# A change to a kernel

A Trainium2 kernel in raw Bass. Each change is traced through the code before it is run; then its result is given, and at the end why.

## The inputs

From the reference program:

~~~python
D_MODEL = 2048
BATCH = 1
SEQ = 256
DEPTH = 1
CHUNK = 64
N_META = 16
MIX_WIDTH = D_MODEL
LRU_WIDTH = MIX_WIDTH // 2
LRU_BLOCKS = 8
LRU_BLOCK_W = LRU_WIDTH // LRU_BLOCKS
CONV_W = 4
LRU_C = 8.0
ATT_HEADS = 8
ATT_QK_DIM = (MIX_WIDTH - LRU_WIDTH) // (2 * ATT_HEADS)
ATT_V_DIM = 2 * ATT_QK_DIM
ATT_WIDTH = ATT_HEADS * ATT_V_DIM
QK_WIDTH = ATT_HEADS * 2 * ATT_QK_DIM
IN_PROJ_WIDTH = 2 * LRU_WIDTH + 2 * QK_WIDTH + ATT_WIDTH
Q_BLOCK = 128
N_GROUPS = 4
EXPERTS_PER_GROUP = 4
N_EXPERTS = N_GROUPS * EXPERTS_PER_GROUP
TOP_K_INNER = 2
D_EXPERT = 512
RMS_EPS = 1e-6
kernel_name = "hybrid_rglru_diffattn_hmoe_block"
_drawn_inputs = setup_inputs
def setup_inputs(seed: int = 0) -> dict:
    key = jax.random.key(seed)
    ks = jax.random.split(key, 28)
    f32 = jnp.float32
    def nrm(k, shape, scale):
        return jax.random.normal(k, shape, f32) * scale
    rad = jax.random.uniform(ks[10], (DEPTH, LRU_WIDTH), f32, 0.9, 0.999)
    s = rad ** (1.0 / LRU_C)
    lru_a_param = jnp.log(s) - jnp.log1p(-s)
    return {
        "x": nrm(ks[0], (BATCH, SEQ, D_MODEL), 1.0),
        "meta_tokens": nrm(ks[1], (N_META, D_MODEL), 1.0),
        "norm1_g": 1.0 + nrm(ks[2], (DEPTH, D_MODEL), 0.02),
        "w_in": nrm(ks[3], (DEPTH, D_MODEL, IN_PROJ_WIDTH), D_MODEL ** -0.5),
        "conv_w": nrm(ks[4], (DEPTH, CONV_W, LRU_WIDTH), CONV_W ** -0.5),
        "conv_b": nrm(ks[5], (DEPTH, LRU_WIDTH), 0.02),
        "gate_a_w": nrm(ks[6], (DEPTH, LRU_BLOCKS, LRU_BLOCK_W, LRU_BLOCK_W), LRU_BLOCK_W ** -0.5),
        "gate_a_b": nrm(ks[7], (DEPTH, LRU_WIDTH), 0.02),
        "gate_x_w": nrm(ks[8], (DEPTH, LRU_BLOCKS, LRU_BLOCK_W, LRU_BLOCK_W), LRU_BLOCK_W ** -0.5),
        "gate_x_b": nrm(ks[9], (DEPTH, LRU_WIDTH), 0.02),
        "lru_a_param": lru_a_param,
        "lambda_q1": nrm(ks[11], (DEPTH, ATT_QK_DIM), 0.1),
        "lambda_k1": nrm(ks[12], (DEPTH, ATT_QK_DIM), 0.1),
        "lambda_q2": nrm(ks[13], (DEPTH, ATT_QK_DIM), 0.1),
        "lambda_k2": nrm(ks[14], (DEPTH, ATT_QK_DIM), 0.1),
        "subln_g": 1.0 + nrm(ks[15], (DEPTH, ATT_V_DIM), 0.02),
        "w_out": nrm(ks[16], (DEPTH, MIX_WIDTH, D_MODEL), MIX_WIDTH ** -0.5),
        "norm2_g": 1.0 + nrm(ks[17], (DEPTH, D_MODEL), 0.02),
        "router_g_w": nrm(ks[18], (DEPTH, D_MODEL, N_GROUPS), D_MODEL ** -0.5),
        "router_g_b": nrm(ks[19], (DEPTH, N_GROUPS), 0.01),
        "router_e_w": nrm(ks[20], (DEPTH, D_MODEL, N_EXPERTS), D_MODEL ** -0.5),
        "router_e_b": nrm(ks[21], (DEPTH, N_EXPERTS), 0.01),
        "exp_w_gate": nrm(ks[22], (DEPTH, N_EXPERTS, D_MODEL, D_EXPERT), D_MODEL ** -0.5),
        "exp_w_up": nrm(ks[23], (DEPTH, N_EXPERTS, D_MODEL, D_EXPERT), D_MODEL ** -0.5),
        "exp_w_down": nrm(ks[24], (DEPTH, N_EXPERTS, D_EXPERT, D_MODEL), D_EXPERT ** -0.5),
        "final_norm_g": 1.0 + nrm(ks[25], (D_MODEL,), 0.02),
    }
def setup_inputs(seed=0):
    import zlib
    import numpy as np
    out = dict(_drawn_inputs(seed))
    spreads = {}
    factors = {'gate_a_b': 8.0,
     'gate_x_b': 8.0,
     'subln_g': 3.583,
     'norm2_g': 3.93,
     'router_g_b': 8.0,
     'router_e_b': 8.0,
     'final_norm_g': 2.721}
    for name, (base, spread) in spreads.items():
        noise = np.random.default_rng([zlib.crc32(name.encode()), seed]).standard_normal(out[name].shape)
        drawn = base * np.exp(spread * noise) if base else spread * noise
        out[name] = __import__('jax').numpy.asarray(drawn.astype(out[name].dtype))
    for name, factor in factors.items():
        out[name] = (out[name] * factor).astype(out[name].dtype)
    return out
~~~

## The kernel

This version passes the check below. Parts that the changes do not touch are left out, as marked.

~~~python
from contextlib import ExitStack
import concourse.bass as bass
from concourse import mybir
P = 128
D = 2048
KC = D // P
TX = 256
NM = 16
T = NM + TX
NT = TX // P
HEADS = 8
DH = 64
# ... lines 13 to 16 left out
NG, EPG = 4, 4
NE = NG * EPG
F = 512
# ... lines 20 to 28 stand in the diff
BIG = 4096.0
# ... lines 30 to 32 left out
N_QKV = 3 * HEADS
N_LRU = 2 * LB
N_OUT = D // P
LRU0 = N_QKV
OUT0 = N_QKV + N_LRU
N_CHUNKS = OUT0 + N_OUT
QKV_RING = 3
RING = 4
F32 = mybir.dt.float32
F32R = mybir.dt.float32r
I32 = mybir.dt.int32
# ... lines 44 to 49 left out
def ds(start, size):
    return bass.ds(start, size)
class Steps:
    def __init__(self, eng, sem):
        self.eng, self.sem, self.base, self.k = eng, sem, 0, 0
    def mark(self, ins):
        self.k += 1
        ins.then_inc(self.sem, 1)
    def wait(self):
        self.eng.wait_ge(self.sem, self.base + self.k)
    def done(self, ins):
        self.mark(ins)
        self.wait()
    def begin(self, base):
        self.base, self.k = base, 0
def looped(eng, steps, first, count, body, per_body, ticks=None):
    start = steps.base + steps.k
    with eng.Fori(first, first + count) as i:
        steps.begin((i - first) * per_body + start)
        body(i)
        assert steps.k == per_body, (steps.k, per_body)
    steps.begin(start + count * per_body)
def at_least(eng, sem, value):
    if isinstance(value, int) and value <= 0:
        return
    eng.wait_ge(sem, value)
def build(nc, x, meta_tokens, norm1_g, w_in, conv_w, conv_b, gate_a_w, gate_a_b, gate_x_w, gate_x_b,
# ... lines 77 to 79 left out
    with ExitStack() as ctx:
        ctx.enter_context(nc.allow_non_contiguous_dma("small parameter loads"))
        def sem(name):
            return ctx.enter_context(nc.semaphore(name))
        base = [(nc.sbuf_base + 31) // 32 * 32]
# ... lines 85 to 87 left out
        def place(name, shape, dt, offset=None):
            n = 4
            for s in shape[1:]:
                n *= s
            n = (n + 31) // 32 * 32
            if offset is None:
                offset = base[0]
                base[0] += n
                assert base[0] <= limit, (name, base[0], limit)
            return nc.alloc_sbuf_tensor_at(name, shape, dt, offset=offset), offset, offset + n
        def region(start, end, *parts):
            o = start
            got = []
            for name, shape, dt in parts:
                t, _, o = place(name, shape, dt, o)
                got.append(t)
            assert o <= end, (parts[-1][0], o, end)
            return got
# ... lines 106 to 112 stand in the diff
        for s in range(RING):
            t, o, _ = place(f"raw{s}", [P, KC, P], F32)
            raw.append(t)
            w_lo.append(place(f"w_lo{s}", [P, KC, P], F32R, o)[0])
            w_hi.append(place(f"w_hi{s}", [P, KC, P], F32R)[0])
# ... lines 118 to 137 stand in the diff
            WREG, WREG_END, ("xt_hi", [P, KC, T], F32R), ("xt_lo", [P, KC, T], F32R),
# ... lines 139 to 148 left out
        def small(name, shape, dt=F32):
            return place(name, shape, dt)[0]
        ident = small("ident", [P, P])
        ltri = small("ltri", [P, P])
# ... lines 153 to 183 stand in the diff
        w_out_rows = w_out[0].rearrange("(c p) n -> p c n", p=P)
        wg_rows = exp_w_gate[0].rearrange("e (p c) f -> e p (c f)", c=KC)
        wu_rows = exp_w_up[0].rearrange("e (p c) f -> e p (c f)", c=KC)
        wd_rows = exp_w_down[0].rearrange("e (c p) d -> e c p d", p=P)
        x_in = [sem(f"x_in{i}") for i in range(3)]
        params_in = sem("params_in")
        misc_in = sem("misc_in")
        gates_in = [sem(f"gates_in{i}") for i in range(2)]
        raw_in = [sem(f"raw_in{i}") for i in range(RING)]
        slot_in = [sem(f"slot_in{i}") for i in range(SLOTS)]
        fgain_in, y_in, out_done = sem("fgain_in"), sem("y_in"), sem("out_done")
        carried = sem("carried")
        consts_ready, act_step, dve_step, pool_step = sem("consts_ready"), sem("act_step"), sem("dve_step"), sem("pool_step")
# ... lines 197 to 201 left out
        hi_ready, lo_ready, chunk_done, acc_out = sem("hi_ready"), sem("lo_ready"), sem("chunk_done"), sem("acc_out")
# ... lines 203 to 212 left out
        gelu_in, gelu_th, gelu_ready = sem("gelu_in"), sem("gelu_th"), sem("gelu_ready")
# ... lines 214 to 228 stand in the diff
        y_half = sem("y_half")
# ... lines 230 to 238 left out
        def apart(eng):
            eng.sem_inc(carried, 1)
# ... lines 241 to 245 left out
        HRS, YSQ, YRS = 36, 38, 40
# ... lines 247 to 255 left out
        def _(sp_e):
# ... lines 257 to 260 left out
            def load_qkv(h, j, first=False):
                n = 3 * h + j
                if not is0(h):
                    eng.wait_ge(chunk_done, n - QKV_RING + 1)
                eng.dma_start(raw[j][:, :, :], qkv_src(h, j)).then_inc(raw_in[j], 16)
            for j in range(3):
                load_qkv(0, j)
                if j == 0:
                    for r, src in ((ROW_G1, norm1_g[0].rearrange("(c p) -> c p", p=P)),
# ... lines 270 to 275 left out
                                   (ROW_SG, subln_g)):
# ... lines 277 to 283 stand in the diff
            eng.dma_start(rb[:, NG:], router_e_b.partition_broadcast(P)).then_inc(misc_in, 16)
# ... lines 285 to 287 left out
            def load_lru(i):
                for s in range(RING):
                    if is0(i):
                        if s < QKV_RING:
                            eng.wait_ge(chunk_done, LRU0 - QKV_RING + s + 1)
                    else:
                        eng.wait_ge(chunk_done, LRU0 + RING * i + s - RING + 1)
# ... lines 295 to 306 left out
            def load_out(m, s):
# ... lines 308 to 332 stand in the diff
            def load_unit(k, e):
                for s in range(PARTS):
                    eng.wait_ge(part_used, PARTS * k + s - SLOTS + 1)
                    load_part(e, s)
# ... lines 337 to 343 stand in the diff
                    load_unit(k, e)
            eng.wait_ge(scattered, 16 * units)
            apart(eng)
            eng.dma_start(fgain[:, :], final_norm_g.partition_broadcast(P)).then_inc(fgain_in, 16)
            yr = y_dram.rearrange("(k t p) d -> p k t d", p=P, t=NT)
            for t in range(NT):
                eng.dma_start(y_rows[:, :, t, :], yr[:, :, t, :]).then_inc(y_in, 16)
# ... lines 351 to 355 left out
        def _(eng):
            step = Steps(eng, pool_step)
            step.done(eng.memset(ident[:, :], 0.0))
            eng.affine_select(out=ident[:, :], in_=ident[:, :], compare_op=ALU.not_equal, fill=1.0, base=0,
                              pattern=[[-1, P]], channel_multiplier=1).then_inc(consts_ready, 1)
            step.done(eng.memset(ones[:, :], 1.0))
            step.mark(eng.affine_select(out=ltri[:, :], in_=ones[:, :], compare_op=ALU.is_gt, fill=0.0, base=0,
# ... lines 363 to 369 stand in the diff
            step.mark(eng.iota(first_no[:, :], [[C, TX // C - 1], [0, NE]], base=C - int(BIG), channel_multiplier=0,
# ... lines 371 to 418 left out
            def keep(m, b):
                eng.wait_ge(h_ready, m + 1)
                eng.tensor_copy(h_res[:, :, ds(m * P, P)], h_s[b][:, :, :]).then_inc(h_kept, 1)
            with eng.Fori(0, N_OUT // 2) as i:
                for b in range(2):
                    keep(2 * i + b, b)
# ... lines 425 to 430 stand in the diff
                eng.wait_ge(y_ready, k)
                apart(eng)
                eng.indirect_dma_start(out=y_dram[:, :], out_offset=bass.IndirectOffsetOnAxis(ap=idx_i[:, 0:1], axis=0),
                                       in_=y_e[:, :], in_offset=None, bounds_check=2 * TX - 1, oob_is_err=False)\
                   .then_inc(scattered, 16)
            def m_low(k, s):
                eng.wait_ge(m_hi_ready, PARTS * k + s + 1)
                n = s % SLOTS
# ... lines 439 to 454 stand in the diff
            scatter(units)
# ... lines 456 to 459 left out
        def _(eng):
            step = Steps(eng, act_step)
            for t in range(NT):
                eng.wait_ge(x_in[t], 16)
                step.mark(eng.activation(junk[:, :], h_res[:, t, :], ACT.Square, accum_out=stat[:, SQ + t:SQ + t + 1]))
                step.wait()
# ... lines 466 to 468 left out
            def hi(n, s, use):
                eng.wait_ge(raw_in[s], 16 * use)
                eng.activation(w_hi[s][:, :, :], raw[s][:, :, :], ACT.Copy).then_inc(hi_ready, 1)
# ... lines 472 to 474 left out
            for c in range(KC):
                eng.wait_ge(xt_turned, c + 1)
                eng.activation(xt_hi[:, c, :], ps[:, 3 + c % 4, 0:T], ACT.Copy,
                               scale=col[:, ROW_G1 + c:ROW_G1 + c + 1]).then_inc(xt_hi_ready, 1)
# ... lines 479 to 568 left out
            def project(i, s, last=False):
                m = RING * i + s
                n = OUT0 + m
                eng.wait_ge(chunk_done, n + 1)
                at_least(eng, o_back, m - 1)
                eng.activation(o_t[s % 2][:, :], ps[:, s % 2, 0:TX], ACT.Copy).then_inc(acc_out, 1)
# ... lines 575 to 585 left out
            for s in range(RING):
                project(N_OUT // RING - 1, s, last=True)
            h_squares(N_OUT - 1, 1)
# ... lines 589 to 596 stand in the diff
            eng.activation(rt[:, 10, :, 1:2], rt[:, 10, :, 0:1], ACT.Exp).then_inc(rt_exp, 1)
            def m_high(k, *parts):
                for s in parts:
                    eng.wait_ge(slot_in[s % SLOTS], 16 * (PARTS // SLOTS * k + s // SLOTS + 1))
                    eng.activation(m_hi[s % SLOTS][:, :], m_raw[s % SLOTS][:, :], ACT.Copy).then_inc(m_hi_ready, 1)
            def y_copy(k, before=None):
                eng.wait_ge(part_used, PARTS * k)
                if not (isinstance(k, int) and k == 1):
# ... lines 605 to 645 stand in the diff
                               accum_out=stat[:, YSQ + t:YSQ + t + 1]).then_inc(y_sq, 1)
        @block.vector
        def _(eng):
# ... lines 649 to 654 left out
            step.wait()
# ... lines 656 to 669 left out
            for c in range(KC):
                eng.wait_ge(xt_hi_ready, c + 1)
                eng.wait_ge(cols_ready, 1)
                eng.scalar_tensor_tensor(out=xt_lo[:, c, :], in0=ps[:, 3 + c % 4, 0:T],
                                         scalar=col[:, ROW_G1 + c:ROW_G1 + c + 1],
                                         in1=xt_hi[:, c, :].bitcast(F32), op0=ALU.mult, op1=ALU.subtract)\
                   .then_inc(xt_lo_ready, 1)
            lo(1, 1)
# ... lines 678 to 684 stand in the diff
            step.done(eng.tensor_scalar(negb[:, 0:2 * LB], col[:, ROW_BA:ROW_BA + 2 * LB], -1.0, None, ALU.mult))
# ... lines 686 to 892 left out
            step.wait()
# ... lines 894 to 898 left out
            step.wait()
# ... lines 900 to 904 left out
            rank = rt[:, 19, :, :]
# ... lines 906 to 937 stand in the diff
                    eng.wait_ge(m_hi_ready, PARTS * k + s + 1)
                    eng.tensor_tensor(m_lo[n][:, :], m_raw[n][:, :], m_hi[n][:, :].bitcast(F32), ALU.subtract)\
                       .then_inc(m_lo_dve, 1)
            def y_add(k):
# ... lines 942 to 952 stand in the diff
            step.done(eng.tensor_tensor(rt[:, 17, :, 3:4], rt[:, 17, :, 1:2], rt[:, 17, :, 2:3], ALU.mult))
# ... lines 954 to 957 left out
            n_over = (TX // C - 1) * NE
            flags, upto, unit_of, junk_w, none = (w[:, j * n_over:(j + 1) * n_over] for j in range(5))
            totals = w[:, 5 * n_over:5 * n_over + NE]
            step.done(eng.tensor_copy(totals, ps[:, 4, 0:NE]))
            def further_units():
# ... lines 963 to 965 left out
                step.mark(eng.memset(none, 0.0))
                step.wait()
# ... lines 968 to 1027 stand in the diff
                eng.wait_ge(y_half, t + 1)
# ... lines 1029 to 1040 left out
        def _(eng):
            eng.wait_ge(consts_ready, 1)
            eng.wait_ge(params_in, 16 * 8)
            eng.transpose(ps[:, 7, 0:N_ROWS], params[0:N_ROWS, :], ident[0:N_ROWS, 0:N_ROWS]).then_inc(params_turned, 1)
            eng.wait_ge(xn_ready, 3)
            for c in range(KC):
                if c >= 4:
                    eng.wait_ge(xt_lo_ready, c - 3)
                cs = slice(c * P, (c + 1) * P)
# ... lines 1050 to 1190 left out
            eng.matmul(ps[:, 3, NE:2 * NE], ones[:, :], m0, start=True, stop=False)
# ... lines 1192 to 1208 stand in the diff
                else:
                    done = sum(1 for q in range(s) if q not in POOL_PARTS)
                    eng.wait_ge(m_lo_dve, LO_DVE * k + done + 1)
            def hidden(k, acc, parts):
# ... lines 1213 to 1220 stand in the diff
                    ins.then_inc(part_used, 1)
            def turn(k, j):
                for f in range(FC):
                    ins = eng.matmul(ps[:, 2, (j * FC + f) * C:(j * FC + f + 1) * C], gu_sb[:, j, f * P:(f + 1) * P],
# ... lines 1225 to 1265 stand in the diff
    return nc
# ... lines 1267 to 1270 left out
def kernel(**inputs):
# ... lines 1272 to 1276 left out
    for name in _INS:
        a = np.ascontiguousarray(inputs[name])
        arrays[f"in_{name}"] = a
        args.append(nc.dram_tensor(f"in_{name}", a.shape, mybir.dt.from_np(a.dtype), kind="ExternalInput").ap())
# ... lines 1281 to 1284 left out
~~~

## The check

Each version is built for the chip and then run in the instruction-level simulator with its race detector on. The run must end, and the outputs must be finite and agree with the reference within bounds. A version can fail by a data race, a semaphore race, a deadlock, NaN or inf, wrong values, a read of memory that it has not written, or a refusal by the build. The simulator fills memory that was never written with NaN and refuses most reads of bytes that still belong to an earlier tile. The race detector takes semaphore waits and drains, with what follows from them, as order. Queue order serves between TensorE's matmuls and transposes, except in the row-tile case below; on another engine it does not order a compute instruction's write after an earlier compute instruction's read, whatever the distance. It also counts as data races, when nothing orders them, two engines on one PSUM bank and 32-partition quadrant, reads included; two matmuls from different row tiles of one tiling mode into one bank and quadrant; and two Pool instructions in which different Q7 cores both read or both write the same 16 partitions, the cores being counted from each operand's start partition. A wait on an engine's compute instruction covers its earlier compute instructions. Most reads of SBUF or PSUM bytes last written under another tensor's name are refused, padding included.

## Change 1, to the kernel above

~~~diff
--- before.py
+++ after.py
@@ -20,9 +20,11 @@
 FC = F // P
 C = 64
 MORE = 2 * TX // C
-SLOTS = 6
-PARTS = 12
-POOL_PARTS = (3, 7, 11)
+N_TAB = MORE + 2
+SLOTS = 12
+PARTS = 24
+PW = 2 * F
+POOL_PARTS = (2, 6, 10, 14, 18, 22)
 LO_DVE = PARTS - len(POOL_PARTS)
 EPS = 1e-6
 LAM_INIT = 0.8 - 0.6
@@ -106,7 +108,8 @@
         h_res, _, _ = place("h_res", [P, NT, D], F32)
         mix_hi, MIX, _ = place("mix_hi", [P, KC, TX], F32R)
         mix_lo, _, MIX_END = place("mix_lo", [P, KC, TX], F32R)
-        hn_hi, hn_lo = region(MIX, MIX_END, ("hn_hi", [P, NT, KC, P], F32R), ("hn_lo", [P, NT, KC, P], F32R))
+        x_g, x_s, x_hl, y_e = region(MIX, MIX_END, ("x_g", [C, D], F32), ("x_s", [P, D], F32R),
+                                     ("x_hl", [P, KC, 2, C], F32R), ("y_e", [C, D], F32))
         xn, metan, junk = region(MIX, MIX_END, ("xn", [P, NT, D], F32), ("metan", [NM, D], F32), ("junk", [P, D], F32))
         STAGE = base[0]
         raw, w_lo, w_hi = [], [], []
@@ -118,20 +121,18 @@
         STAGE_END = base[0]
         WREG = base[0]
         m_raw, m_lo, m_hi = [], [], []
-        for n in range(SLOTS - 1):
-            t, o, _ = place(f"m_raw{n}", [P, D], F32)
+        SLOT_BYTES = 4 * PW
+        for n in range(SLOTS):
+            here = None if n < SLOTS - 2 else STAGE + 2 * SLOT_BYTES * (n - (SLOTS - 2))
+            t, o, _ = place(f"m_raw{n}", [P, PW], F32, here)
             m_raw.append(t)
-            m_lo.append(place(f"m_lo{n}", [P, D], F32R, o)[0])
-            m_hi.append(place(f"m_hi{n}", [P, D], F32R)[0])
+            m_lo.append(place(f"m_lo{n}", [P, PW], F32R, o)[0])
+            m_hi.append(place(f"m_hi{n}", [P, PW], F32R, None if here is None else here + SLOT_BYTES)[0])
         WREG_END = base[0]
-        SLOT_BYTES = 4 * D
-        m_raw.append(place("m_raw5", [P, D], F32, STAGE)[0])
-        m_lo.append(place("m_lo5", [P, D], F32R, STAGE)[0])
-        m_hi.append(place("m_hi5", [P, D], F32R, STAGE + SLOT_BYTES)[0])
-        (x_f, x_hl, gu_sb, e_rec, h_f, h_hl, sel, y_e, rt) = region(
-            STAGE + 2 * SLOT_BYTES, STAGE_END, ("x_f", [P, KC, C], F32), ("x_hl", [P, KC, 2, C], F32R),
-            ("gu_sb", [P, 2, F], F32), ("e_rec", [P, FC, C], F32), ("h_f", [P, FC, C], F32),
-            ("h_hl", [P, FC, 2, C], F32R), ("sel", [P, NT, C], F32R), ("y_e", [C, D], F32),
+        g2b, hn_rows, gu_sb, th, h_f, h_hl, sel, ident_r, rt = region(
+            STAGE + 4 * SLOT_BYTES, STAGE_END, ("g2b", [P, D], F32), ("hn_rows", [P, NT, KC, P], F32),
+            ("gu_sb", [P, 2, F], F32), ("th", [P, FC, C], F32), ("h_f", [P, FC, C], F32),
+            ("h_hl", [P, FC, 2, C], F32R), ("sel", [P, NT, C], F32), ("ident_r", [P, P], F32R),
             ("rt", [P, 20, NT, NE], F32))
         (xt_hi, xt_lo, q_t, k_t, v_t, v_tm, v_meta, s_sb, a_sb, at_x, at_m, o_sb, u_pad, yg_t, xc, e_ri, r_ri, a_t, tg,
          lr1, lr2, lr3, gl1, gl2, hs_t, g_w, lru_f, mix_f) = region(
@@ -153,31 +154,33 @@
         ones = small("ones", [P, P])
         params = small("params", [P, P])
         col = small("col", [P, N_ROWS])
-        g2e = small("g2e", [P, KC])
         lam_in = small("lam_in", [P, 4, DH])
         bias = small("bias", [P, SW])
         rw = small("rw", [P, KC, NG + NE])
         rb = small("rb", [P, NG + NE])
         slot_no = small("slot_no", [P, C])
         pair = small("pair", [P, C])
-        row_col = small("row_col", [P, NT])
+        row_col = small("row_col", [P, NT, 2])
         expert_no = small("expert_no", [P, (TX // C - 1) * NE])
         first_no = small("first_no", [P, (TX // C - 1) * NE])
-        unit_no = small("unit_no", [P, MORE + 1])
-        tab = small("tab", [P, 2, MORE + 1])
-        tab_i = small("tab_i", [P, MORE + 3], I32)
+        unit_no = small("unit_no", [P, N_TAB])
+        tab = small("tab", [P, 2, N_TAB])
+        tab_i = small("tab_i", [P, N_TAB + 2], I32)
         stat = small("stat", [P, 96])
         negb = small("negb", [P, 3 * LB])
         sp = small("sp", [P, 8, LB])
         o_t = [small(f"o_t{i}", [P, TX]) for i in range(2)]
-        idx_f = small("idx_f", [C, 1])
+        idx_n = small("idx_n", [C, 1], I32)
+        idx_m = small("idx_m", [C, 1], I32)
         idx_i = small("idx_i", [C, 1], I32)
+        idx_g = small("idx_g", [C, 1], I32)
         h_s = [small(f"h_s{i}", [P, NT, P]) for i in range(2)]
         h_tt = [small(f"h_t{i}", [P, TX]) for i in range(2)]
         sg = small("sg", [P, 1])
         junk_a = small("junk_a", [P, NT, P])
         ps = ctx.enter_context(nc.psum_tensor("ps", [P, 8, 512], F32))
         y_dram = nc.dram_tensor("expert_rows", [2 * TX, D], F32, kind="Internal").ap()
+        hn_dram = nc.dram_tensor("normed_rows", [TX, D], F32, kind="Internal").ap()
         x_rows = x.rearrange("b (t p) d -> p (b t) d", p=P)
         out_rows = out.rearrange("b (t p) d -> p (b t) d", p=P)
         w_in_rows = w_in[0].rearrange("(c p) n -> p c n", p=P)
@@ -214,15 +217,18 @@
         o_back, h_ready, h_kept, h_turned, h_t_ready, logits_done = (
             sem("o_back"), sem("h_ready"), sem("h_kept"), sem("h_turned"), sem("h_t_ready"), sem("logits_done"))
         h_sq = sem("h_sq")
-        h_ms, h_rstd, hn_hi_ready, hn_lo_ready = sem("h_ms"), sem("h_rstd"), sem("hn_hi_ready"), sem("hn_lo_ready")
+        h_ms, h_rstd, hn_scaled, hn_ready, hn_out, g2b_in = (
+            sem("h_ms"), sem("h_rstd"), sem("hn_scaled"), sem("hn_ready"), sem("hn_out"), sem("g2b_in"))
+        ident_r_ready = sem("ident_r_ready")
         rt_max, rt_exp = sem("rt_max"), sem("rt_exp")
         members, ranks_done, sel_ready, tab_ready = (
             sem("members"), sem("ranks_done"), sem("sel_ready"), sem("tab_ready"))
         m_hi_ready, m_lo_dve, m_lo_pool = sem("m_hi_ready"), sem("m_lo_dve"), sem("m_lo_pool")
-        part_used, gathered, listed, x_f_ready, x_hi_ready, x_ready = (
-            sem("part_used"), sem("gathered"), sem("listed"), sem("x_f_ready"), sem("x_hi_ready"), sem("x_ready"))
-        g_copied, u_copied, g_turned, u_turned, e_neg_ready = (
-            sem("g_copied"), sem("u_copied"), sem("g_turned"), sem("u_turned"), sem("e_neg_ready"))
+        part_used, gathered, listed, x_hi_ready, x_lo_ready = (
+            sem("part_used"), sem("gathered"), sem("listed"), sem("x_hi_ready"), sem("x_lo_ready"))
+        x_turned, x_even, x_odd = sem("x_turned"), sem("x_even"), sem("x_odd")
+        g_copied, u_copied, g_turned, u_turned, th_ready = (
+            sem("g_copied"), sem("u_copied"), sem("g_turned"), sem("u_turned"), sem("th_ready"))
         h_f_ready, h_hi_ready, h_ready_e, idx_next, idx_ready = (
             sem("h_f_ready"), sem("h_hi_ready"), sem("h_ready_e"), sem("idx_next"), sem("idx_ready"))
         y_top, y_ready, scattered = sem("y_top"), sem("y_ready"), sem("scattered")
@@ -277,7 +283,6 @@
                         eng.dma_start(params[r:r + src.shape[0], :], src).then_inc(params_in, 16)
             for k, lam in enumerate((lambda_q1, lambda_q2, lambda_k1, lambda_k2)):
                 eng.dma_start(lam_in[:, k, :], lam.partition_broadcast(P)).then_inc(misc_in, 16)
-            eng.dma_start(g2e[:, :], norm2_g[0].rearrange("(p c) -> p c", c=KC)).then_inc(misc_in, 16)
             eng.dma_start(rw[:, :, 0:NG], router_g_w[0].rearrange("(c p) g -> p c g", p=P)).then_inc(misc_in, 16)
             eng.dma_start(rw[:, :, NG:], router_e_w[0].rearrange("(c p) g -> p c g", p=P)).then_inc(misc_in, 16)
             eng.dma_start(rb[:, 0:NG], router_g_b.partition_broadcast(P)).then_inc(misc_in, 16)
@@ -308,25 +313,34 @@
                 eng.wait_ge(chunk_done, OUT0 + m - RING + 1)
                 eng.dma_start(raw[s][:, :, :], w_out_rows[:, :, ds(m * P, P)]).then_inc(raw_in[s], 16)
             def load_part(e, s):
-                if s < 8:
-                    rows = (wg_rows if s < 4 else wu_rows)[ds(e, 1), :, (s % 4) * D:(s % 4 + 1) * D]
-                    rows = rows.rearrange("e p n -> (e p) n")
+                if s < 16:
+                    rows = (wg_rows if s < 8 else wu_rows)[ds(e, 1), :, (s % 8) * PW:(s % 8 + 1) * PW]
                 else:
-                    rows = wd_rows[ds(e, 1), s - 8].rearrange("e p n -> (e p) n")
-                eng.dma_start(m_raw[s % SLOTS][:, :], rows).then_inc(slot_in[s % SLOTS], 16)
+                    rows = wd_rows[ds(e, 1), (s - 16) // 2, :, (s % 2) * PW:(s % 2 + 1) * PW]
+                eng.dma_start(m_raw[s % SLOTS][:, :], rows.rearrange("e p n -> (e p) n")).then_inc(slot_in[s % SLOTS], 16)
             for s in range(RING):
                 load_out(s, s)
             eng.wait_ge(mix_hi_ready, KC)
             eng.wait_ge(mix_lo_ready, KC)
             for s in range(RING):
                 load_out(RING + s, s)
-                load_part(0, s)
-            load_part(0, RING)
+                load_part(0, 2 * s)
+                load_part(0, 2 * s + 1)
+            load_part(0, 8)
+            load_part(0, 9)
             for i in range(2, N_OUT // RING):
                 for s in range(RING):
                     load_out(RING * i + s, s)
             eng.wait_ge(chunk_done, OUT0 + N_OUT - RING + 1)
-            load_part(0, 5)
+            load_part(0, 10)
+            load_part(0, 11)
+            eng.wait_ge(chunk_done, OUT0 + N_OUT - RING + 2)
+            eng.dma_start(g2b[:, :], norm2_g[0].partition_broadcast(P)).then_inc(g2b_in, 16)
+            hn_out_rows = hn_dram.rearrange("(t p) d -> p t d", p=P)
+            for t in range(NT):
+                eng.wait_ge(hn_ready, t + 1)
+                eng.dma_start(hn_out_rows[:, t, :], hn_rows[:, t, :, :].rearrange("p c q -> p (c q)"))\
+                   .then_inc(hn_out, 16)
             for s in range(SLOTS, PARTS):
                 eng.wait_ge(part_used, s - SLOTS + 1)
                 load_part(0, s)
@@ -337,7 +351,7 @@
             with eng.Fori(1, NE) as k:
                 load_unit(k, k)
             eng.wait_ge(tab_ready, 1)
-            units = eng.value_load(tab_i[0:1, MORE + 1:MORE + 2], min_val=NE, max_val=NE + MORE)
+            units = eng.value_load(tab_i[0:1, N_TAB:N_TAB + 1], min_val=NE, max_val=NE + MORE)
             with eng.Fori(NE, NE + MORE) as k:
                 with eng.If(units > k):
                     e = eng.value_load(tab_i[0:1, ds(k - NE, 1)], min_val=0, max_val=NE - 1)
@@ -363,7 +377,7 @@
                                         pattern=[[1, P]], channel_multiplier=-1))
             step.mark(eng.iota(slot_no[:, :], [[1, C]], base=0, channel_multiplier=0,
                                allow_small_or_imprecise_dtypes=True))
-            step.mark(eng.iota(unit_no[:, :], [[1, MORE + 1]], base=NE, channel_multiplier=0,
+            step.mark(eng.iota(unit_no[:, :], [[1, N_TAB]], base=NE, channel_multiplier=0,
                                allow_small_or_imprecise_dtypes=True))
             step.mark(eng.iota(expert_no[:, :], [[0, TX // C - 1], [1, NE]], base=0, channel_multiplier=0,
                                allow_small_or_imprecise_dtypes=True))
@@ -425,6 +439,17 @@
             eng.wait_ge(h_ms, 1)
             eng.tensor_tensor(stat[:, HRS:HRS + NT], stat[:, HRS:HRS + NT], stat[:, NH:NH + NT], ALU.pow)\
                .then_inc(h_rstd, 1)
+            eng.wait_ge(g2b_in, 16)
+            for t in range(NT):
+                eng.wait_ge(hn_scaled, t + 1)
+                eng.tensor_tensor(hn_rows[:, t, :, :], hn_rows[:, t, :, :],
+                                  g2b[:, :].rearrange("p (q c) -> p c q", c=KC), ALU.mult).then_inc(hn_ready, 1)
+            def gather(k):
+                eng.wait_ge(idx_next, k + 1)
+                apart(eng)
+                eng.indirect_dma_start(out=x_g[:, :], out_offset=None, in_=hn_dram[:, :],
+                                       in_offset=bass.IndirectOffsetOnAxis(ap=idx_g[:, 0:1], axis=0),
+                                       bounds_check=TX - 1, oob_is_err=False).then_inc(gathered, 16)
             def scatter(k):
                 eng.wait_ge(idx_ready, k)
                 apart(eng)
@@ -439,16 +464,22 @@
                 eng.tensor_tensor(m_lo[n][:, :], m_raw[n][:, :], m_hi[n][:, :].bitcast(F32), ALU.subtract)\
                    .then_inc(m_lo_pool, 1)
             def unit(k):
-                m_low(k, 3)
+                m_low(k, 2)
+                m_low(k, 6)
+                gather(k + 1)
+                m_low(k, 10)
                 if not is0(k):
                     scatter(k)
-                m_low(k, 7)
-                m_low(k, 11)
+                m_low(k, 14)
+                m_low(k, 18)
+                m_low(k, 22)
+            eng.wait_ge(hn_out, 16 * NT)
+            gather(0)
             unit(0)
             with eng.Fori(1, NE) as k:
                 unit(k)
             eng.wait_ge(tab_ready, 1)
-            units = eng.value_load(tab_i[0:1, MORE + 1:MORE + 2], min_val=NE, max_val=NE + MORE)
+            units = eng.value_load(tab_i[0:1, N_TAB:N_TAB + 1], min_val=NE, max_val=NE + MORE)
             with eng.Fori(NE, NE + MORE) as k:
                 with eng.If(units > k):
                     unit(k)
@@ -589,8 +620,9 @@
             eng.wait_ge(h_rstd, 1)
             eng.wait_ge(h_kept, N_OUT)
             for t in range(NT):
-                eng.activation(hn_hi[:, t, :, :], h_res[:, t, :].rearrange("p (q c) -> p c q", c=KC), ACT.Copy,
-                               scale=stat[:, HRS + t:HRS + t + 1]).then_inc(hn_hi_ready, 1)
+                eng.activation(hn_rows[:, t, :, :], h_res[:, t, :].rearrange("p (q c) -> p c q", c=KC), ACT.Copy,
+                               scale=stat[:, HRS + t:HRS + t + 1]).then_inc(hn_scaled, 1)
+            eng.activation(ident_r[:, :], ident[:, :], ACT.Copy).then_inc(ident_r_ready, 1)
             eng.wait_ge(rt_max, 1)
             eng.activation(rt[:, 2, :, 0:NG], rt[:, 1, :, 0:NG], ACT.Exp).then_inc(rt_exp, 1)
             eng.wait_ge(rt_max, 2)
@@ -605,41 +637,47 @@
                     eng.wait_ge(scattered, 16 * (k - 1 if before is None else before))
                 eng.activation(y_e[:, :].rearrange("p (b d) -> p b d", b=4), ps[0:C, 3:7, :], ACT.Copy)\
                    .then_inc(y_top, 1)
-            def x_high(k, half):
-                eng.wait_ge(x_f_ready, 2 * k + half + 1)
-                cs = slice(half * KC // 2, (half + 1) * KC // 2)
-                eng.activation(x_hl[:, cs, 0, :], x_f[:, cs, :], ACT.Copy).then_inc(x_hi_ready, 1)
+            def x_high(k):
+                eng.wait_ge(gathered, 16 * (k + 1))
+                at_least(eng, x_turned, 4 * k)
+                eng.activation(x_s[0:C, :], x_g[:, :], ACT.Copy).then_inc(x_hi_ready, 1)
+            def x_out(k, j):
+                eng.wait_ge(x_turned, 4 * k + j + 1)
+                eng.activation(x_hl[:, 4 * j:4 * j + 4, :, :].rearrange("p c h s -> p (c h s)"), ps[:, 7, :], ACT.Copy)\
+                   .then_inc(x_even, 1)
             def unit(k):
-                m_high(k, 0, 1)
+                m_high(k, *range(0, 8))
                 if not is0(k):
                     y_copy(k)
-                m_high(k, 2, 3, 4)
-                eng.wait_ge(part_used, PARTS * k + 4)
+                m_high(k, *range(8, 13))
+                x_high(k + 1)
+                m_high(k, 13)
+                eng.wait_ge(part_used, PARTS * k + 8)
                 eng.activation(gu_sb[:, 0, :], ps[:, 0, :], ACT.Copy).then_inc(g_copied, 1)
-                m_high(k, 5)
+                m_high(k, *range(14, 18))
                 eng.wait_ge(g_turned, k + 1)
-                eng.activation(e_rec[:, :, :].rearrange("p f c -> p (f c)"), ps[:, 2, 0:FC * C], ACT.Exp, scale=-1.0)\
-                   .then_inc(e_neg_ready, 1)
-                m_high(k, 6, 7, 8)
-                eng.wait_ge(part_used, PARTS * k + 8)
+                eng.activation(th[:, :, :].rearrange("p f c -> p (f c)"), ps[:, 2, 0:FC * C], ACT.Tanh, scale=0.5)\
+                   .then_inc(th_ready, 1)
+                m_high(k, *range(18, 22))
+                eng.wait_ge(part_used, PARTS * k + 16)
                 eng.activation(gu_sb[:, 1, :], ps[:, 1, :], ACT.Copy).then_inc(u_copied, 1)
-                m_high(k, 9)
-                x_high(k + 1, 0)
+                x_out(k + 1, 0)
                 eng.wait_ge(h_f_ready, k + 1)
                 eng.activation(h_hl[:, :, 0, :], h_f[:, :, :], ACT.Copy).then_inc(h_hi_ready, 1)
-                x_high(k + 1, 1)
-                m_high(k, 10, 11)
-            x_high(0, 0)
-            x_high(0, 1)
+                x_out(k + 1, 2)
+                m_high(k, 22, 23)
+            x_high(0)
+            x_out(0, 0)
+            x_out(0, 2)
             unit(0)
             with eng.Fori(1, NE) as k:
                 unit(k)
             eng.wait_ge(tab_ready, 1)
-            units = eng.value_load(tab_i[0:1, MORE + 1:MORE + 2], min_val=NE, max_val=NE + MORE)
+            units = eng.value_load(tab_i[0:1, N_TAB:N_TAB + 1], min_val=NE, max_val=NE + MORE)
             with eng.Fori(NE, NE + MORE) as k:
                 with eng.If(units > k):
                     unit(k)
-            y_copy(units, eng.value_load(tab_i[0:1, MORE + 2:MORE + 3], min_val=NE - 1, max_val=NE + MORE - 1))
+            y_copy(units, eng.value_load(tab_i[0:1, N_TAB + 1:N_TAB + 2], min_val=NE - 1, max_val=NE + MORE - 1))
             for t in range(NT):
                 eng.wait_ge(ysum_ready, t + 1)
                 eng.activation(yout[:, t, :], ysum[:, t, :], ACT.Square,
@@ -678,7 +716,7 @@
             p = col[:, ROW_LA:ROW_LA + LB]
             step.done(eng.tensor_scalar(sp[:, 5, :], p, -1.0, None, ALU.mult))
             step.done(eng.tensor_tensor(sp[:, 0, :], p, sp[:, 5, :], ALU.min))
-            eng.wait_ge(misc_in, 16 * 9)
+            eng.wait_ge(misc_in, 16 * 8)
             step.done(eng.tensor_tensor(lam_in[:, 0:2, :], lam_in[:, 0:2, :], lam_in[:, 2:4, :], ALU.mult))
             step.done(eng.tensor_reduce(stat[:, LP:LP + 2], lam_in[:, 0:2, :], AX.X, ALU.add))
             eng.tensor_scalar(sg[:, 0:1], col[:, ROW_SG:ROW_SG + 1], 1.0 - LAM_INIT, None, ALU.mult).then_inc(sp_e_in, 1)
@@ -906,32 +944,30 @@
             step.done(eng.scalar_tensor_tensor(out=rank, in0=ps[:, 3, 0:NT * NE].rearrange("p (t e) -> p t e", t=NT),
                                                scalar=1.0, in1=member, op0=ALU.add, op1=ALU.mult))
             step.done(eng.tensor_scalar(rank, rank, -1.0, None, ALU.add))
+            step.done(eng.tensor_copy(row_col[:, :, 1], stat[:, 86:88]))
             def select(e, first):
                 for t in range(NT):
                     eng.tensor_scalar(sel[:, t, :], slot_no[:, :], first, rank[:, t, ds(e, 1)], ALU.add, ALU.is_equal)\
                        .then_inc(sel_ready, 1)
-                eng.tensor_copy(row_col[:, :].unsqueeze(2), rt[:, 18, :, ds(e, 1)]).then_inc(sel_ready, 1)
+                eng.tensor_copy(row_col[:, :, 0:1], rt[:, 18, :, ds(e, 1)]).then_inc(sel_ready, 1)
+            def list_out(k):
+                eng.wait_ge(listed, k + 1)
+                step.mark(eng.tensor_scalar(idx_n[:, :], ps[0:C, 7, 0:1], BIG, None, ALU.add))
+                eng.tensor_copy(idx_g[:, :], ps[0:C, 7, 1:2]).then_inc(idx_next, 1)
+            def x_low(k):
+                eng.wait_ge(x_hi_ready, k + 1)
+                eng.tensor_tensor(x_s[C:2 * C, :], x_g[:, :], x_s[0:C, :].bitcast(F32), ALU.subtract)\
+                   .then_inc(x_lo_ready, 1)
+            def x_out(k, j):
+                eng.wait_ge(x_turned, 4 * k + j + 1)
+                eng.tensor_copy(x_hl[:, 4 * j:4 * j + 4, :, :].rearrange("p c h s -> p (c h s)"), ps[:, 0, :])\
+                   .then_inc(x_odd, 1)
             zero = stat[:, 92:93]
             select(0, zero)
-            for t in range(NT):
-                eng.wait_ge(hn_hi_ready, t + 1)
-                eng.scalar_tensor_tensor(out=hn_lo[:, t, :, :], in0=h_res[:, t, :].rearrange("p (q c) -> p c q", c=KC),
-                                         scalar=stat[:, HRS + t:HRS + t + 1], in1=hn_hi[:, t, :, :].bitcast(F32),
-                                         op0=ALU.mult, op1=ALU.subtract).then_inc(hn_lo_ready, 1)
-            def x_full(k, half):
-                eng.wait_ge(gathered, 2 * k + half + 1)
-                w = KC // 2
-                cs = slice(half * w, (half + 1) * w)
-                eng.tensor_tensor(x_f[:, cs, :], ps[:, 7 - 7 * half, :].rearrange("p (c s) -> p c s", c=w),
-                                  g2e[:, cs].unsqueeze(2).to_broadcast([P, w, C]), ALU.mult).then_inc(x_f_ready, 1)
-            def x_low(k, half):
-                eng.wait_ge(x_hi_ready, 2 * k + half + 1)
-                cs = slice(half * KC // 2, (half + 1) * KC // 2)
-                eng.tensor_tensor(x_hl[:, cs, 1, :], x_f[:, cs, :], x_hl[:, cs, 0, :].bitcast(F32), ALU.subtract)\
-                   .then_inc(x_ready, 1)
-            def next_rows(k):
-                eng.wait_ge(listed, k + 1)
-                eng.tensor_scalar(idx_f[:, :], ps[0:C, 3, 0:1], BIG, None, ALU.add).then_inc(idx_next, 1)
+            list_out(0)
+            step.wait()
+            step.done(eng.tensor_copy(idx_m[:, :], idx_n[:, :]))
+            select(1, zero)
             def m_low(k, *parts):
                 for s in parts:
                     n = s % SLOTS
@@ -942,11 +978,9 @@
                 eng.wait_ge(y_top, k)
                 y = y_e[:, :].rearrange("p (b d) -> p b d", b=4)
                 eng.tensor_tensor(y, ps[C:2 * C, 3:7, :], y, ALU.add).then_inc(y_ready, 1)
-            x_full(0, 0)
-            x_full(0, 1)
-            x_low(0, 0)
-            x_low(0, 1)
-            next_rows(0)
+            x_low(0)
+            x_out(0, 1)
+            x_out(0, 3)
             eng.wait_ge(rt_exp, 2)
             step.done(eng.tensor_reduce(rt[:, 17, :, 1:2], rt[:, 2, :, 0:NG], AX.X, ALU.add))
             step.done(eng.tensor_scalar(rt[:, 17, :, 2:3], rt[:, 10, :, 1:2], 1.0, None, ALU.add))
@@ -968,60 +1002,66 @@
                 step.done(eng.tensor_tensor_scan(upto, flags, none, 0.0, ALU.add, ALU.add))
                 step.done(eng.scalar_tensor_tensor(out=unit_of, in0=upto, scalar=float(NE - 1), in1=flags, op0=ALU.add,
                                                    op1=ALU.mult))
-                for j in range(MORE + 1):
+                for j in range(N_TAB):
                     for k, row in ((0, expert_no), (1, first_no)):
                         step.done(eng.scalar_tensor_tensor(out=junk_w, in0=unit_of, scalar=unit_no[:, j:j + 1],
                                                            in1=row[:, :], op0=ALU.is_equal, op1=ALU.mult,
                                                            accum_out=tab[:, k, j:j + 1]))
                 step.done(eng.tensor_scalar(tab[:, 1, :], tab[:, 1, :], BIG, None, ALU.add))
-                step.mark(eng.tensor_copy(tab_i[:, 0:MORE + 1], tab[:, 0, :]))
+                step.mark(eng.tensor_copy(tab_i[:, 0:N_TAB], tab[:, 0, :]))
                 for j in range(2):
-                    step.mark(eng.tensor_scalar(tab_i[:, MORE + 1 + j:MORE + 2 + j], upto[:, n_over - 1:n_over],
+                    step.mark(eng.tensor_scalar(tab_i[:, N_TAB + j:N_TAB + j + 1], upto[:, n_over - 1:n_over],
                                                 float(NE - j), None, ALU.add))
                 step.wait()
                 eng.memset(stat[:, 94:95], 0.0).then_inc(tab_ready, 1)
-            flat_e = e_rec[:, :, :].rearrange("p f c -> p (f c)")
+            flat_t = th[:, :, :].rearrange("p f c -> p (f c)")
             flat_h = h_f[:, :, :].rearrange("p f c -> p (f c)")
             def unit(k, following):
-                m_low(k, 0, 1)
+                m_low(k, 0, 1, 3, 4, 5)
+                list_out(k + 1)
+                m_low(k, 7, 8)
                 if not is0(k):
                     y_add(k)
-                m_low(k, 2, 4, 5)
-                eng.wait_ge(e_neg_ready, k + 1)
-                step.done(eng.tensor_scalar(flat_e, flat_e, 1.0, None, ALU.add))
-                step.done(eng.reciprocal(flat_e, flat_e))
-                step.done(eng.tensor_tensor(flat_e, ps[:, 2, 0:FC * C], flat_e, ALU.mult))
+                m_low(k, 9, 11)
+                following()
+                m_low(k, 12, 13)
+                x_low(k + 1)
+                m_low(k, 15, 16, 17)
+                eng.wait_ge(th_ready, k + 1)
+                step.mark(eng.scalar_tensor_tensor(out=flat_t, in0=flat_t, scalar=1.0, in1=ps[:, 2, 0:FC * C],
+                                                   op0=ALU.add, op1=ALU.mult))
                 if not is0(k):
                     eng.wait_ge(scattered, 16 * k)
-                eng.tensor_copy(idx_i[:, :], idx_f[:, :]).then_inc(idx_ready, 1)
-                m_low(k, 6, 8, 9)
-                following()
-                x_full(k + 1, 0)
+                eng.tensor_copy(idx_i[:, :], idx_m[:, :]).then_inc(idx_ready, 1)
+                eng.wait_ge(idx_ready, k + 1)
+                step.mark(eng.tensor_copy(idx_m[:, :], idx_n[:, :]))
+                m_low(k, 19, 20, 21)
+                x_out(k + 1, 1)
+                step.wait()
                 eng.wait_ge(u_turned, k + 1)
-                eng.tensor_tensor(flat_h, ps[:, 2, FC * C:2 * FC * C], flat_e, ALU.mult).then_inc(h_f_ready, 1)
-                x_low(k + 1, 0)
+                eng.scalar_tensor_tensor(out=flat_h, in0=flat_t, scalar=0.5, in1=ps[:, 2, FC * C:2 * FC * C],
+                                         op0=ALU.mult, op1=ALU.mult).then_inc(h_f_ready, 1)
                 eng.wait_ge(h_hi_ready, k + 1)
                 eng.tensor_tensor(h_hl[:, :, 1, :], h_f[:, :, :], h_hl[:, :, 0, :].bitcast(F32), ALU.subtract)\
                    .then_inc(h_ready_e, 1)
-                next_rows(k + 1)
-                x_full(k + 1, 1)
-                x_low(k + 1, 1)
-                m_low(k, 10)
-            unit(0, lambda: select(1, zero))
+                x_out(k + 1, 3)
+                m_low(k, 23)
+            unit(0, lambda: select(2, zero))
             further_units()
-            looped(eng, step, 1, NE - 2, lambda k: unit(k, lambda: select(k + 1, zero)), 3)
-            expert = eng.value_load(tab_i[0:1, 0:1], min_val=0, max_val=NE - 1)
-            unit(NE - 1, lambda: select(expert, tab[:, 1, 0:1]))
+            looped(eng, step, 1, NE - 3, lambda k: unit(k, lambda: select(k + 2, zero)), 3)
+            for j in range(2):
+                expert = eng.value_load(tab_i[0:1, j:j + 1], min_val=0, max_val=NE - 1)
+                unit(NE - 2 + j, lambda: select(expert, tab[:, 1, j:j + 1]))
             k0 = step.base + step.k
-            units = eng.value_load(tab_i[0:1, MORE + 1:MORE + 2], min_val=NE, max_val=NE + MORE)
+            units = eng.value_load(tab_i[0:1, N_TAB:N_TAB + 1], min_val=NE, max_val=NE + MORE)
             with eng.Fori(NE, NE + MORE) as k:
                 with eng.If(units > k):
                     step.begin(k0 + (k - NE) * 3)
-                    expert = eng.value_load(tab_i[0:1, ds(k - NE + 1, 1)], min_val=0, max_val=NE - 1)
-                    unit(k, lambda: select(expert, tab[:, 1, ds(k - NE + 1, 1)]))
+                    expert = eng.value_load(tab_i[0:1, ds(k - NE + 2, 1)], min_val=0, max_val=NE - 1)
+                    unit(k, lambda: select(expert, tab[:, 1, ds(k - NE + 2, 1)]))
             y_add(units)
             for t in range(NT):
-                eng.wait_ge(y_in, 16 * (t + 1)) if False else eng.wait_ge(y_in, 16 * NT)
+                eng.wait_ge(y_in, 16 * NT)
                 eng.scalar_tensor_tensor(out=ysum[:, t, :], in0=y_rows[:, 0, t, :],
                                          scalar=stat[:, W12 + 2 * t:W12 + 2 * t + 1], in1=h_res[:, t, :],
                                          op0=ALU.mult, op1=ALU.add).then_inc(y_half, 1)
@@ -1192,17 +1232,20 @@
             eng.matmul(ps[:, 3, NE:2 * NE], ltri[:, :], m1, start=False, stop=True)
             eng.matmul(ps[:, 4, 0:NE], ones[:, :], m0, start=True, stop=False)
             eng.matmul(ps[:, 4, 0:NE], ones[:, :], m1, start=False, stop=True).then_inc(ranks_done, 1)
-            def gather(k, half):
-                for c in range(half * KC // 2, (half + 1) * KC // 2):
-                    o = ps[:, 7 - 7 * half, (c % 8) * C:(c % 8 + 1) * C]
-                    for j, (part, t) in enumerate(((hn_hi, 0), (hn_hi, 1), (hn_lo, 0), (hn_lo, 1))):
-                        ins = eng.matmul(o, part[:, t, c, :], sel[:, t, :], start=(j == 0), stop=(j == 3))
-                ins.then_inc(gathered, 1)
             def lists(k):
+                eng.wait_ge(sel_ready, 3 * (k + 1))
                 for t in range(NT):
-                    ins = eng.matmul(ps[0:C, 3, 0:1], sel[:, t, :].bitcast(F32), row_col[:, t:t + 1],
-                                     start=(t == 0), stop=(t == NT - 1))
+                    ins = eng.matmul(ps[0:C, 7, 0:2], sel[:, t, :], row_col[:, t, :], start=(t == 0), stop=(t == NT - 1))
                 ins.then_inc(listed, 1)
+            def turn_x(k, j):
+                if j < 2:
+                    eng.wait_ge(x_lo_ready, k + 1)
+                else:
+                    eng.wait_ge((x_even, x_odd)[j % 2], 2 * k + 1)
+                for c in range(4):
+                    ins = eng.matmul(ps[:, 7 - 7 * (j % 2), c * P:(c + 1) * P], x_s[:, (4 * j + c) * P:(4 * j + c + 1) * P],
+                                     ident_r[:, :], start=True, stop=True)
+                ins.then_inc(x_turned, 1)
             def split_ready(k, s):
                 if s in POOL_PARTS:
                     eng.wait_ge(m_lo_pool, len(POOL_PARTS) * k + POOL_PARTS.index(s) + 1)
@@ -1213,8 +1256,8 @@
                 for s in parts:
                     split_ready(k, s)
                     n = s % SLOTS
-                    for c in range(4):
-                        kc = 4 * (s % 4) + c
+                    for c in range(2):
+                        kc = 2 * (s % 8) + c
                         for w in (m_hi, m_lo):
                             ins = eng.matmul(ps[:, acc, :], x_hl[:, kc, :, :], w[n][:, c * F:(c + 1) * F],
                                              start=(kc == 0 and w is m_hi), stop=(kc == KC - 1 and w is m_lo))
@@ -1225,41 +1268,41 @@
                                      pair[:, :], start=True, stop=True)
                 ins.then_inc((g_turned, u_turned)[j], 1)
             def unit(k):
-                eng.wait_ge(x_ready, 2 * (k + 1))
-                hidden(k, 0, (0, 1, 2, 3))
-                hidden(k, 1, (4, 5))
+                eng.wait_ge(x_even, 2 * (k + 1))
+                eng.wait_ge(x_odd, 2 * (k + 1))
+                lists(k + 1)
+                hidden(k, 0, range(0, 8))
+                hidden(k, 1, range(8, 12))
                 eng.wait_ge(g_copied, k + 1)
-                at_least(eng, h_f_ready, k)
                 turn(k, 0)
-                hidden(k, 1, (6, 7))
-                eng.wait_ge(sel_ready, 3 * (k + 2))
-                gather(k + 1, 0)
+                hidden(k, 1, range(12, 16))
+                eng.wait_ge(idx_next, k + 2)
+                turn_x(k + 1, 0)
+                turn_x(k + 1, 1)
                 eng.wait_ge(u_copied, k + 1)
                 turn(k, 1)
+                turn_x(k + 1, 2)
+                turn_x(k + 1, 3)
+                eng.wait_ge(h_ready_e, k + 1)
                 at_least(eng, y_ready, k)
-                lists(k + 1)
-                gather(k + 1, 1)
-                eng.wait_ge(h_ready_e, k + 1)
-                eng.wait_ge(idx_next, k + 2)
-                for f in range(FC):
-                    s = 8 + f
+                for s in range(16, 24):
+                    f = (s - 16) // 2
                     split_ready(k, s)
-                    for b in range(4):
+                    for b in range(2):
                         for w in (m_hi, m_lo):
-                            ins = eng.matmul(ps[:, 3 + b, :], h_hl[:, f, :, :], w[s % SLOTS][:, b * F:(b + 1) * F],
+                            ins = eng.matmul(ps[:, 3 + 2 * (s % 2) + b, :], h_hl[:, f, :, :],
+                                             w[s % SLOTS][:, b * F:(b + 1) * F],
                                              start=(f == 0 and w is m_hi), stop=(f == FC - 1 and w is m_lo))
                     ins.then_inc(part_used, 1)
-            eng.wait_ge(sel_ready, 3)
-            eng.wait_ge(hn_hi_ready, NT)
-            eng.wait_ge(hn_lo_ready, NT)
-            gather(0, 0)
-            gather(0, 1)
             lists(0)
+            eng.wait_ge(ident_r_ready, 1)
+            for j in range(4):
+                turn_x(0, j)
             unit(0)
             with eng.Fori(1, NE) as k:
                 unit(k)
             eng.wait_ge(tab_ready, 1)
-            units = eng.value_load(tab_i[0:1, MORE + 1:MORE + 2], min_val=NE, max_val=NE + MORE)
+            units = eng.value_load(tab_i[0:1, N_TAB:N_TAB + 1], min_val=NE, max_val=NE + MORE)
             with eng.Fori(NE, NE + MORE) as k:
                 with eng.If(units > k):
                     unit(k)
~~~

### Trace

1. Hunks in order.
- Constants: `SLOTS = 12`, `PARTS = 24`, `PW = 1024`, six Pool parts, `N_TAB = 10`.
- MIX: `x_g`, `x_s`, `x_hl`, `y_e` replace `hn_hi`/`hn_lo`.
- STAGE: slots 10 and 11, then `g2b`, `hn_rows`, `gu_sb`, `th`, `h_f`, `h_hl`, `sel` (F32), `ident_r`, `rt`.
- Smalls: `row_col` [P,NT,2], `idx_n`/`idx_m`/`idx_i`/`idx_g`, DRAM `hn_dram`; `g2e` goes.
- Semaphores: `x_turned`, `x_even`, `x_odd`, `th_ready` and others.
- SP: halved parts, `g2b` load, `hn_dram` stores.
- Pool: norm gain, indirect `gather`, later `scatter`.
- ACT: `hn_rows`, `ident_r`, `x_high`, `x_out`, Tanh.
- DVE: `list_out`, `x_low`, `x_out`, new `unit` order, selects two units ahead.
- PE: `lists` into bank 7, `turn_x` into banks 7 and 0, new wait list in `unit`.

2. Space. MIX holds 2 × 16384 = 32768 bytes. The four new tensors take 8192 each, exactly 32768. STAGE holds 4 × 16384 = 65536. The slots take 16384, then 8192 + 16384 + 4096 + 1024 + 1024 + 2048 + 512 + 512 + 2560 = 36352, giving 52736. WREG keeps 10 × 8192 = 81920, as 5 × 16384 before. All fit.

3. Does a STAGE load overwrite a live ring slot? Slots 10 and 11 cover bytes 0 to 16384, which is ring slot 0, and follow `chunk_done` `OUT0 + N_OUT - RING + 1`. `g2b` covers 16384 to 24576, ring slot 1's raw, and follows the same count plus one. `hn_rows` and `ident_r` are written by ACT after every `project`, each of which waited for its chunk.

4. Layout of the gathered rows. `hn_rows[:, t, c, q]` holds element q·16 + c, and `g2b` is viewed in the same `"p (q c) -> p c q"` order. Column block c of a gathered row, turned by `ident_r`, puts element q·16 + c on partition q. That agrees with `"e (p c) f -> e p (c f)"`. The output columns are 64 high then 64 low, the `(h s)` order of `x_hl`. The split operands are written as F32R by ACT and DVE.

5. DRAM order. Pool waits `hn_out` at 32 before `gather(0)`, and each store waits `hn_ready` t + 1. Each gather waits `idx_next` k + 1. For x_g's next overwrite, `gather(k+1)` needs `idx_next` k + 2, hence `listed` k + 2, hence PE past `x_even` and `x_odd` 2(k+1), hence `turn_x(k, …)` past `x_lo_ready` k + 1. Both readers of `x_g` are done. Empty slots should index row 0, so no row of `x_g` stays unwritten; the source of `stat[:, 86:88]` is left out.

6. Selection. `select(0)`, `select(1)` are up front, unit 0 selects 2, the loop k = 1..13 selects 3..15, units 14 and 15 take table entries 0 and 1, and k = 23 takes entry 9 of ten. `sel` is overwritten by `following()` only after `list_out(k+1)` waited `listed` k + 2. The marks per unit are `list_out`, `flat_t` and `idx_m`: three, matching `per_body`.

7. Index registers. Unit 0: `idx_n` becomes list 1, `idx_i` takes list 0 from `idx_m`, the wait on `idx_ready` covers both the older `idx_n` write and the `idx_m` read, and then `idx_m` takes list 1. The last `step.wait()` precedes the next `list_out`. Ordered.

8. Banks 7 and 0. `turn_x(k+1, 0)` waits `idx_next` k + 2, after DVE's reads of bank 7. `turn_x(k+1, 1)` into bank 0 follows PE's wait on `g_copied`. `turn_x` 2 and 3 wait `x_even`/`x_odd` 2(k+1) + 1, and the next unit's `hidden` into bank 0 waits `x_odd` 2(k+2). No overlap here.

9. Bank 2. Its accesses in unit k are:
- PE `turn(k, 0)` writes columns 0:256.
- ACT Tanh reads 0:256.
- DVE `flat_t` reads it with `in1=ps[:, 2, 0:FC * C]`.
- PE `turn(k, 1)` writes columns 256:512.
- DVE `flat_h` reads 256:512 after `u_turned`.

Is `turn(k, 1)` after DVE's first read? Before the change, PE waited `sel_ready` 3(k+2) ahead of `turn(k, 1)`. That increment came from `following()`, which stood after the `step.done` product reading bank 2. The change moves `following()` ahead of the `flat_t` operation and removes that PE wait from this spot.

10. What now precedes `turn(0, 1)` in unit 0, besides `x_even` 2, `x_odd` 2, `sel_ready` 6 and `g_copied` 1, with values:
- `split_ready` for parts 0 to 15. The last DVE part needed is 15, and DVE issues `m_low(k, 15, 16, 17)` before the bank 2 read.
- `idx_next` 2, from `list_out(1)`, earlier on DVE.
- `x_lo_ready` 2, from `x_low(1)`, also earlier.
- `u_copied` 1, from ACT.

None is incremented by DVE at or after `flat_t`.

11. Could `u_copied` carry the order through ACT? Before it ACT runs Tanh, then `m_high(k, *range(18, 22))`, then waits `part_used` 16. Parts 18 to 21 wait `slot_in`, whose loads wait `part_used` 7 to 10. Those come from PE matmuls on parts up to 9, needing no DVE work past part 9. Tanh itself waits only `g_turned`, so ACT's own read is ordered before `turn(k, 1)` and DVE's is not.

12. Could Pool carry it? The Pool parts PE needs by then are 2, 6, 10 and 14. `scatter(k)`, which stands before 14, waits `idx_ready` k; that belongs to unit k − 1 and precedes this read. The first signals to other engines after `flat_t` are `idx_ready` k + 1, then `m_lo_dve` for 19 to 21 and `x_odd`; PE does not wait on `idx_ready`, and consumes the others only after `turn(k, 1)`. So `ps[:, 2, 256:512]` can be written by PE while DVE reads `ps[:, 2, 0:256]`.

13. Disjoint columns do not help. The Trainium skill's PSUM page states that a PE write and a VectorE read in one bank and quadrant collide even at disjoint columns; both span all four quadrants. The check names this as a data race. It exists in every unit from unit 0.

14. Remaining places. The removed `at_least(h_f_ready, k)` before `turn(k, 0)` is replaced by the previous unit's `h_ready_e` wait, which follows `flat_h` on DVE. Banks 3 to 6 still wait `y_ready` k. No wait cycle appears: PE's early `lists(k+1)` needs selections made a unit before.

15. Ranking: layout, space and index pipeline close. The unordered pair `turn(k, 1)` against `flat_t` on bank 2 has no closing line, and a detector that goes by waits should report it in the first unit. Forecast: a data race, a PSUM bank conflict between TensorE and VectorE.

Verdict before the run: it fails with a data race (chance of passing: 8 in 100).

### Result

The version failed with a data race.

~~~text
PsumBankConflict: PSUM bank conflict (core 0): PE WRITE(ps) and the earlier DVE READ(ps) both use PSUM bank 2, partitions 0-31, and nothing orders them: the earlier instruction is DVE instruction #478 and engine PE is only synchronized with DVE instructions through #475.
Prior Instruction I-2766 : DVE TensorScalarPtr wait:S[th_ready]>=1 out=[dt.float32@th_110_set:[[256, 128], [1, 256]]] in=[dt.float32@th_110_set:[[256, 128], [1, 256]], 1, dt.float32@ps_set+1024:[[4096, 128], [1, 256]]] op0=AluOpType.add reverse0=False op1=AluOpType.mult reverse1=False apply_transpose=False is_tensor_scalar_addr=False is_scalar_tensor_tensor=True is_tensor_tensor_scan=False negate_second_output=False  update:S[dve_step]++1
Current Instruction I-5154 :  PE Matmult wait:S[u_copied]>=1 out=[dt.float32@ps_set+1280:[[4096, 128], [1, 64]]] in=[dt.float32@pair_158_set:[[64, 128], [1, 64]], dt.float32@gu_sb_109_set+512:[[1024, 128], [1, 128]]] start_tensor_calc=True stop_tensor_calc=True tile_size=(128, 128) tile_position=(0, 0) 
~~~

## Trying a fix

Steps 9 to 12 found it: DVE #478 is unit 0's `flat_t` product, I-5154 is `turn(0, 1)` at column 256, and PE is ordered only through DVE #475. A repair must supply a later DVE signal; `idx_ready` k + 1 already follows `flat_t`.

~~~diff
--- before.py
+++ after.py
@@ -1281,4 +1281,5 @@
                 turn_x(k + 1, 1)
                 eng.wait_ge(u_copied, k + 1)
+                eng.wait_ge(idx_ready, k + 1)
                 turn(k, 1)
                 turn_x(k + 1, 2)
~~~

The wait on `idx_ready` covers DVE's earlier read of bank 2. The new risk is a cycle: that increment needs `scattered` 16 * k, whose `scatter(k)` stands before Pool's part 14, which PE has already used, and `th_ready`, which follows `turn(k, 0)`. No cycle appears. Later increments follow the counted ones on DVE. A second fault behind the first, likely in left-out lines, is the main doubt. Chance of passing: 83 in 100.

The patched version passed the check.

The run confirms that a wait on `idx_ready` ends the conflict in the simulator; the patched version was not run on a chip. It cures the fault with more order than needed: from unit 1, `turn(k, 1)` and `turn_x` 2 also wait for `scatter(k)` to land. `turn_x` 3 did so already, because its `x_odd` increment follows DVE's wait on `scattered`. Placing `flat_t` before DVE's `m_low` of part 15 would also serve, untested, because PE already waits for that part; a later DVE signal is thus not the only repair.

## Why change 1 failed

The deciding rule is in the check: two engines on one PSUM bank and quadrant must be ordered, reads included. Before the change, PE's `sel_ready` wait protected these lines, because `following()` came after DVE's product. So did PE's wait for part 6, which step 9 did not list: DVE's `m_low(k, 6, 8, 9)` also came after the product, and PE used part 6 before `turn(k, 1)`. In the changed version the last DVE part that PE needs there, part 15, is split before `flat_t`, so both orders were lost.

A chip is exposed too: the Trainium skill's PSUM page says that a TensorE write and a VectorE read in one bank and quadrant at the same time collide even at disjoint columns, mostly with wrong data for the reader.

The trace in hindsight. The forecast was right. Steps 9 to 13 decided it, naming the pair, bank 2, the moved `following()` and the missing order in unit 0. Recounted: loads for parts 18 to 21 wait `part_used` 7 to 10, hence PE parts up to 9; part 15 is the last DVE part PE needs; the STAGE sum is 52736 of 65536. Step 5 rested on a left-out line for `stat[:, 86:88]` and said so. The failing run stopped at the conflict, so it settles no other doubt; the patched version leaves the layout, index and gather code as it was, and its pass in the simulator supports those closings.

To carry over. When a signalling step is moved earlier on one engine, or the wait for it moves on another, list the accesses that the old wait also ordered. For PSUM, check that something still orders each of them, reads included, with another engine's accesses to the same bank and quadrant, even at other columns.
